# A change to a kernel

A Trainium2 kernel in Tile. Each change is traced through the code before it is run; then its result is given, and at the end why.

## The inputs

From the reference program:

~~~python
D_MODEL = 1024
BATCH = 1
SEQ = 512
DEPTH = 2
CHUNK = 64
N_A = DEPTH // 2
N_B = DEPTH - N_A
HGRN_EXPAND = 128
HGRN_HEADS = D_MODEL // 128
HGRN_FDIM = HGRN_HEADS * HGRN_EXPAND
HGRN_VDIM = D_MODEL // HGRN_HEADS
DIFF_HEADS = D_MODEL // 128
DIFF_HEAD_DIM = D_MODEL // DIFF_HEADS // 2
Q_BLOCK = 128
REL_BUCKETS = 32
REL_MAX_DIST = 128
D_FF = 4 * D_MODEL
EPS = 1e-6
NEG_INF = -1e30
DEPTH_2 = 1
MEM_LEN = 256
ATTN_HEADS = 16
ATTN_KV_HEADS = 4
HEAD_DIM = 64
WINDOW = 128
BLOCK = 128
SSD_EXPAND = 2
D_INNER = SSD_EXPAND * D_MODEL
SSD_HEAD_DIM = 64
SSD_HEADS = D_INNER // SSD_HEAD_DIM
SSD_GROUPS = 8
D_STATE = 128
CONV_K = 5
CHUNK_2 = 128
X_HEADS = 4
X_HEAD_DIM = 128
D_FF_2 = 4 * D_MODEL
Q_W = ATTN_HEADS * HEAD_DIM
KV_W = ATTN_KV_HEADS * HEAD_DIM
BC_W = SSD_GROUPS * D_STATE
XBC_W = D_INNER + 2 * BC_W
DT_W = 2 * SSD_HEADS
GATE_W = 2 * D_MODEL
OFF_K = Q_W
OFF_V = OFF_K + KV_W
OFF_Z = OFF_V + KV_W
OFF_XBC = OFF_Z + D_INNER
OFF_DT = OFF_XBC + XBC_W
def setup_inputs(seed=0):
    out = dict(first_inputs(seed))
    for name, value in second_inputs(seed + 1).items():
        if name != "x":
            out[name + "_2"] = value
    return out
def setup_inputs(seed=0):
    import zlib
    import numpy as np
    out = dict(_drawn_inputs(seed))
    spreads = {}
    factors = {'b_norm_pre': 3.893,
     'norm_mix_2': 7.063,
     'attn_sink_2': 8.0,
     'conv_b_2': 8.0,
     'd_skip_2': 8.0,
     'ssd_norm_2': 8.0,
     'norm_cross_2': 8.0,
     'norm_mem_2': 8.0,
     'norm_ffn_2': 4.789,
     'norm_final_2': 2.932}
    for name, (base, spread) in spreads.items():
        noise = np.random.default_rng([zlib.crc32(name.encode()), seed]).standard_normal(out[name].shape)
        drawn = base * np.exp(spread * noise) if base else spread * noise
        out[name] = __import__('jax').numpy.asarray(drawn.astype(out[name].dtype))
    for name, factor in factors.items():
        out[name] = (out[name] * factor).astype(out[name].dtype)
    return out
~~~

## The kernel

This version passes the check below. Parts that the changes do not touch are left out, as marked.

~~~python
import math
from contextlib import ExitStack
import numpy as np
import concourse.bass as bass
import concourse.tile as tile
from concourse import mybir
F32 = mybir.dt.float32
F32R = mybir.dt.float32r
U8 = mybir.dt.uint8
AF = mybir.ActivationFunctionType
ALU = mybir.AluOpType
AX = mybir.AxisListType
PSUM = bass.MemoryType.PSUM
DRAM = bass.MemoryType.DRAM
P = 128
S = 512
D = 1024
NT = 4
EPS = 1e-6
BIG = 1e30
def shape_constants():
    s = np.arange(P)[:, None]
# ... lines 23 to 26 left out
        same = (s // (2 * b)) == (t // (2 * b))
# ... lines 28 to 48 left out
def vw(ap, off, dims):
    return bass.AP(tensor=ap.tensor, offset=ap.offset + off, ap=[list(ap.ap[0])] + [list(x) for x in dims])
def dr(ap, off, dims):
    return bass.AP(tensor=ap.tensor, offset=ap.offset + off, ap=[list(x) for x in dims])
class Weights:
    def __init__(s, nc, raw_p, spl_p, specs, live, raws):
        s.nc, s.raw_p, s.spl_p, s.specs, s.live, s.raws = nc, raw_p, spl_p, specs, live, raws
        s.half = [(i, j) for i, sp in enumerate(specs) for j in range(s._parts(sp))]
        s.first = []
        n = 0
        for sp in specs:
            s.first.append(n)
            n += s._parts(sp)
        s.first.append(n)
        s.raw, s.hl = {}, {}
        s.n_dma = s.n_spl = s.n_get = 0
    @staticmethod
    def _parts(sp):
        return max(1, sp[1] // 4)
    def _dma(s, q):
# ... lines 69 to 71 left out
        raw = s.raw_p.tile([P, 1024], F32, tag="raw", name="raw")
# ... lines 73 to 82 left out
        s.raw[q] = v
    def _split(s, q):
        i, j = s.half[q]
        name, nk, cols = s.specs[i][:3]
        gain = s.specs[i][3] if len(s.specs[i]) > 3 else None
        w = sum(c[3] for c in cols)
        r = s.raw.pop(q)
        kp = min(4, nk)
        hl = s.spl_p.tile([P, 2, kp * w], F32R, tag="hl", name="hl")
        h = hl[:, 0].rearrange("p (k n) -> p k n", k=kp)
        l = hl[:, 1].rearrange("p (k n) -> p k n", k=kp)
        if gain is None:
            s.nc.scalar.activation(out=h, in_=r, func=AF.Copy)
            eng = s.nc.gpsimd if name in s.on_pool else s.nc.vector
            eng.tensor_tensor(out=l, in0=r, in1=h.bitcast(F32), op=ALU.subtract)
        else:
            for k in range(4):
                g = s.gain(gain, 4 * j + k)
                s.nc.scalar.activation(out=h[:, k], in_=r[:, k], func=AF.Copy, scale=g)
                s.nc.vector.scalar_tensor_tensor(out=l[:, k], in0=r[:, k], scalar=g, in1=h[:, k].bitcast(F32),
                                                 op0=ALU.mult, op1=ALU.subtract)
        s.hl.setdefault(i, []).append((h, l))
    def ahead(s, i):
        n = s.first[-1]
        while s.n_spl < n and s.n_spl < s.first[i] + s.live:
            s._loads()
            s._split(s.n_spl)
            s.n_spl += 1
        s._loads()
    def _loads(s):
        while s.n_dma < s.first[-1] and s.n_dma < s.n_spl + s.raws:
            s._dma(s.n_dma)
            s.n_dma += 1
    def get(s, name, hold=None):
        i = s.n_get
        assert s.specs[i][0] == name, (s.specs[i][0], name)
        s.n_get += 1
        s.ahead(i if hold is None else hold)
        assert len(s.hl[i]) == s._parts(s.specs[i]), name
        r = s.hl.pop(i)
        return [(h[:, k], l[:, k]) for h, l in r for k in range(h.shape[1])]
class Work:
    def __init__(s, t, words):
        s.t, s.words = t, words
        s.phase()
    def phase(s):
        s.pos, s.tags = 0, {}
    def top(s, words, i):
        return s.t[:, s.words - (i + 1) * words:s.words - i * words]
    def get(s, tag, words, bufs=1):
        if tag not in s.tags:
            s.tags[tag] = [s.pos, words, bufs, 0]
            s.pos += words * bufs
            assert s.pos <= s.words, (tag, s.pos, s.words)
        e = s.tags[tag]
        assert e[1] == words and e[2] == bufs
        o = e[0] + (e[3] % bufs) * words
        e[3] += 1
        return s.t[:, o:o + words]
def together(*works, until=None):
    works = list(works)
    while works:
        for w in list(works):
            try:
                mark = next(w)
            except StopIteration:
                mark = until
            if mark == until and (until or w.gi_frame is None):
                works.remove(w)
def body(ctx, tc, I, out, dbg=None, stop=None):
    nc = tc.nc
    dbg = dbg or {}
    pool = lambda name, bufs, **k: ctx.enter_context(tc.tile_pool(name=name, bufs=bufs, **k))
    const = pool("const", 1)
    fix = pool("fix", 1)
    raw_p = pool("raw", 3)
    spl_p = pool("spl", 6)
    sm = pool("sm", 6)
    ps_m = pool("ps_m", 3, space=PSUM)
    ps_s = pool("ps_s", 5, space=PSUM)
    drp = pool("drp", 1, space=DRAM)
    def PM():
        return ps_m.tile([P, 512], F32, tag="m", name="psm")
    def PS():
        return ps_s.tile([P, 512], F32, tag="s", name="pss")
    W = lambda n: I[n]
    awin, kvw, win = I["a_w_in"][0], I["w_kv"], I["w_in_2"][0]
    specs = []
    def ig(j):
        specs.append((f"i{j}", 8, [(awin, 0, 2048 + 256 * j, 256)]))
    def fq(h):
        specs.append((f"fq{h}", 8, [(awin, 0, 1024 + 128 * h, 128), (awin, 0, 128 * h, 128)]))
    def gg(j):
        specs.append((f"g{j}", 8, [(awin, 0, 3072 + 256 * j, 256)]))
    def full(name, ap, c0, n=256, gain=None):
        specs.append((name, 8, [(ap, 0, c0, n)], gain))
    def halfk(name, ap, k0, ncol=4):
        for u in range(ncol):
            specs.append((f"{name}{u}", 4, [(ap, k0, 256 * u, 256)]))
    def mlp_specs(pre, up, down):
        for q in range(4):
            for u in range(4):
                full(f"{pre}up{q}{u}", up, q * 1024 + u * 256)
            if q < 3:
                for u in range(4):
                    specs.append((f"{pre}dn{q}{u}", 8, [(down, q * 8, 256 * u, 256)]))
            else:
                halfk(f"{pre}dn3a", down, 24)
                halfk(f"{pre}dn3b", down, 28)
# ... lines 192 to 208 left out
    OFF_K, OFF_V, OFF_Z, OFF_X, OFF_DT, OFF_G = 1024, 1280, 1536, 3584, 7680, 7744
    wssd = I["w_ssd_branch_2"][0]
    def sxbc(g):
        full(f"sx{g}", win, OFF_X + 256 * g)
        specs.append((f"sbc{g}", 8, [(win, 0, OFF_X + 2048 + 128 * g, 128), (win, 0, OFF_X + 3072 + 128 * g, 128)]))
    def so3(g):
        for u in range(2):
            specs.append((f"so3{g}{u}", 2, [(wssd, 2 * g, 512 * u, 512)]))
    sxbc(0)
    full("dt", win, OFF_DT, 64)
    for g in range(8):
        full(f"sz{g}", win, OFF_Z + 256 * g)
        if g < 7:
            sxbc(g + 1)
        else:
            so3(6)
        if g in (2, 4, 6):
# ... lines 226 to 240 left out
    WT = Weights(nc, raw_p, spl_p, specs, 6, 3)
    WT.on_pool = {"m0up00", "m0up01", "m1up00", "m1up01", "sx0", "sbc0", "xq0", "xq1", "m2up00", "m2up01"}
    h = fix.tile([P, NT, D], F32, name="h")
    ACC = fix.tile([P, NT * D], F32, name="ACC")
    acc = ACC.rearrange("p (t d) -> p t d", t=NT)
    XTh = fix.tile([P, 8, S], F32R, name="XTh")
    XTl = fix.tile([P, 8, S], F32R, name="XTl")
    UAh = fix.tile([P, 4, S], F32R, name="UAh")
    UAl = fix.tile([P, 4, S], F32R, name="UAl")
    ident = const.tile([P, P], F32, name="ident")
# ... lines 251 to 255 left out
    eps = const.tile([P, 1], F32, name="eps")
    nc.vector.memset(eps, EPS)
    one = const.tile([P, 1], F32, name="one")
    nc.vector.memset(one, 1.0)
    masks = const.tile([P, 8, P], U8, name="masks")
    def colof(nm, k):
        c = col[nm] + k
        return COL[:, c:c + 1]
    st = {}
    def open_b():
        st["ctx"] = ExitStack()
        bp = st["ctx"].enter_context(tc.tile_pool(name="bp", bufs=1))
        ev = st["ctx"].enter_context(tc.tile_pool(name="ev", bufs=2))
        st["UBh"] = bp.tile([P, 4, S], F32R, name="UBh")
        st["UBl"] = bp.tile([P, 4, S], F32R, name="UBl")
        st["GP"] = bp.tile([P, D], F32, name="GP")
        st["ev"] = ev
        WW = 8448
        st["wk"] = Work(bp.tile([P, WW], F32, name="WK"), WW)
    open_b()
    ctx.callback(lambda: st["ctx"].close())
    g_first = st["GP"]
    nc.gpsimd.dma_start(g_first, dr(I["a_norm_pre"], 0, [[0, P], [1, D]]))
    def uk(k):
        if k < 4:
            return UAh[:, k], UAl[:, k]
        return st["UBh"][:, k - 4], st["UBl"][:, k - 4]
    def xk(k):
        return XTh[:, k], XTl[:, k]
    def mm3(ps, a, b, first, last):
        nc.tensor.matmul(ps, a[0], b[0], start=first, stop=False)
        nc.tensor.matmul(ps, a[0], b[1], start=False, stop=False)
        nc.tensor.matmul(ps, a[1], b[0], start=False, stop=last)
    def split(dst, src, scale=None):
        hi, lo = dst
        if scale is None:
            nc.scalar.activation(out=hi, in_=src, func=AF.Copy)
            nc.vector.tensor_tensor(out=lo, in0=src, in1=hi.bitcast(F32), op=ALU.subtract)
        else:
            nc.scalar.activation(out=hi, in_=src, func=AF.Copy, scale=scale)
            nc.vector.scalar_tensor_tensor(out=lo, in0=src, scalar=scale, in1=hi.bitcast(F32), op0=ALU.mult, op1=ALU.subtract)
    def rstd(ss, n, width):
        sd = sm.tile([P, 8], F32, tag="sd", name="sd")[:, :width]
        nc.scalar.activation(out=sd, in_=ss, func=AF.Sqrt, scale=1.0 / n, bias=eps)
        r = sm.tile([P, 8], F32, tag="rr", name="rr")[:, :width]
        nc.vector.reciprocal(out=r, in_=sd)
        return r
    def ev_y():
        return st["ev"].tile([P, D], F32, tag="y", name="y")
    def norm_places(first, n):
        top = st["wk"].top
        st["junk"] = top(1024, first)
        ys = [top(1024, first + 1 + i) for i in range(n)]
        st["i"] = 0
        def y():
            st["i"] += 1
            i = st["i"] % (n + 2)
            return ys[i] if i < n else ev_y()
        st["y"] = y
    def ssq(src):
        ss = sm.tile([P, 8], F32, tag="ss", name="ss")[:, :1]
        nc.scalar.activation(out=st["junk"], in_=src, func=AF.Square, accum_out=ss)
        return ss
    def gains(*aps):
        out = []
        for i, ap in enumerate(aps):
            g = st["wk"].top(1024, i)
            nc.gpsimd.dma_start(g, dr(ap, 0, [[0, P], [1, D]]))
            out.append(g)
        return out
    def norm_T(t, src, gain, dst):
        r = rstd(ssq(src), D, 1)
        y = st["y"]()
        if gain is None:
            nc.vector.tensor_scalar(out=y, in0=src, scalar1=r, scalar2=None, op0=ALU.mult)
        else:
            nc.vector.scalar_tensor_tensor(out=y, in0=src, scalar=r, in1=gain, op0=ALU.mult, op1=ALU.mult)
        for kb in range(2):
            ps = PS()
            for j in range(4):
                k = kb * 4 + j
                nc.tensor.transpose(ps[:, j * P:(j + 1) * P], y[:, k * P:(k + 1) * P], ident)
            dh, dl = dst(kb)
            tk = slice(t * P, (t + 1) * P)
            split((dh[:, :, tk], dl[:, :, tk]), ps.rearrange("p (k n) -> p k n", k=4))
    def XB(kb):
        return XTh[:, 4 * kb:4 * kb + 4], XTl[:, 4 * kb:4 * kb + 4]
    def feat(w, src, evac, n_k=8, width=S):
        for n in range(2):
            ps = PM()
            for k in range(n_k):
                wh, wl = w[k]
                c = slice(n * P, (n + 1) * P)
                mm3(ps[:, :width], (wh[:, c], wl[:, c]), src(k), k == 0, k == n_k - 1)
            evac(n, ps[:, :width])
    def feat_first(ws, src, evacs):
        pss = [[(PM if i == 0 else PS)() for n in range(2)] for i, _ in enumerate(ws)]
        for hf in range(2):
            for w, pp in zip(ws, pss):
                for n in range(2):
                    for k in range(8):
# ... lines 357 to 360 left out
                        mm3(pp[n][:, tk], (wh[:, c], wl[:, c]), (xh[:, tk], xl[:, tk]), k == 0, k == 7)
        for pp, ev in zip(pss, evacs):
            for n in range(2):
                ev(n, pp[n])
    def tok(w, src, evac, n_k=8, tiles=NT):
        for t in range(0, tiles, 2):
            ps = PM()
            for j in range(2):
                o = ps[:, j * 256:(j + 1) * 256]
                tk = slice((t + j) * P, (t + j + 1) * P)
                for k in range(n_k):
                    xh, xl = src(k)
                    mm3(o, (xh[:, tk], xl[:, tk]), w[k], k == 0, k == n_k - 1)
            evac(slice(t, t + 2), ps.rearrange("p (a b) -> p a b", a=2))
# ... lines 375 to 389 left out
    def add_to(dst, ps, first):
        if first:
            nc.vector.tensor_copy(out=dst, in_=ps)
        else:
            nc.vector.tensor_tensor(out=dst, in0=ps, in1=dst, op=ALU.add)
    def load_gp(ap):
        nc.scalar.dma_start(st["GP"], dr(ap, 0, [[0, P], [1, D]]))
    def post_norm(t):
        ss = ssq(acc[:, t])
        nc.gpsimd.tensor_tensor(out=acc[:, t], in0=acc[:, t], in1=st["GP"], op=ALU.mult)
        r = rstd(ss, D, 1)
        nc.vector.scalar_tensor_tensor(out=h[:, t], in0=acc[:, t], scalar=r, in1=h[:, t], op0=ALU.mult, op1=ALU.add)
    def dump(name, ap, t):
        if name in dbg:
            nc.sync.dma_start(dbg[name][t * P:(t + 1) * P, :], ap)
    def mlp(pre, post, after):
        wk = st["wk"]
        wk.phase()
        first = {}
        def up_evac(u):
            def f(n, ps):
                i = u * 2 + n
                rl = wk.get("rl", 512, 3)
                nc.scalar.activation(out=rl, in_=ps, func=AF.Relu)
                sq = wk.get("sq", 512, 3)
                nc.vector.tensor_tensor(out=sq, in0=rl, in1=ps, op=ALU.mult)
                split(uk(i), sq)
            return f
        for q in range(4):
            us = 0
            if q == 0:
                i0 = WT.n_get
                ws = [WT.get(f"{pre}up00"), WT.get(f"{pre}up01", hold=i0)]
                feat_first(ws, xk, [up_evac(0), up_evac(1)])
                us = 2
            for u in range(us, 4):
                feat(WT.get(f"{pre}up{q}{u}"), xk, up_evac(u))
            if q < 3:
                for u in range(4):
                    def ev(t, ps, u=u, q=q):
                        if post:
                            add_to(acc[:, t, u * 256:(u + 1) * 256], ps, q == 0)
                        else:
                            add_to(h[:, t, u * 256:(u + 1) * 256], ps, False)
                    tok(WT.get(f"{pre}dn{q}{u}"), uk, ev)
            else:
                dst = acc if post else h
                for u in range(4):
                    tok(WT.get(f"{pre}dn3a{u}"), uk,
                        lambda t, ps, u=u: add_to(dst[:, t, u * 256:(u + 1) * 256], ps, False), n_k=4)
                last_rows(f"{pre}dn3b", lambda k: uk(k + 4),
                          lambda t, up, ps: add_to(dst[:, t, up * 512:(up + 1) * 512], ps, False), after)
    norm_places(0, 2)
    for t in range(NT):
        norm_T(t, h[:, t], g_first, XB)
    load_gp(I["a_norm_post"][0])
    rows = [("a_lb", 0, 8), ("a_gate_norm", 0, 1), ("b_subln", 0, 1), ("ssd_norm_2", 0, 16), ("b_norm_pre", 0, 8),
            ("kv_norm", None, 8)]
    col = {}
    n_rows = sum(r[2] for r in rows)
    ROWS = st["ev"].tile([P, D], F32, tag="y", name="y")[:n_rows, :P]
    o = 0
    for nm, i, n in rows:
        src = I[nm] if i is None else I[nm][i]
        nc.scalar.dma_start(ROWS[o:o + n], src.rearrange("(k p) -> k p", p=P))
        col[nm] = o
        o += n
    COL = const.tile([P, n_rows], F32, name="COL")
    WT.gain = lambda nm, k: COL[:, col[nm] + k:col[nm] + k + 1]
    ps = PS()
    nc.tensor.transpose(ps[:, :n_rows], ROWS, ident[:n_rows, :n_rows])
    nc.scalar.activation(out=COL, in_=ps[:, :n_rows], func=AF.Copy)
    y = st["ev"].tile([P, D], F32, tag="y", name="y")
    nc.scalar.dma_start(y, I["c_masks"].rearrange("p a b -> p (a b)"))
    nc.vector.tensor_copy(out=masks, in_=y.rearrange("p (a b) -> p a b", a=8))
    wk = st["wk"]
    lbt = const.tile([P, 4, 8], F32, name="lbt")
    a0 = COL[:, col["a_lb"]:col["a_lb"] + 8]
    e_, p_, lb, oml = (lbt[:, i] for i in range(4))
    nc.vector.tensor_tensor(out=e_, in0=a0, in1=a0, op=ALU.subtract)
    nc.scalar.activation(out=e_, in_=e_, func=AF.Exp)
    nc.vector.reciprocal(out=p_, in_=e_)
    nc.vector.tensor_tensor(out=p_, in0=e_, in1=p_, op=ALU.mult)
    nc.vector.tensor_tensor(out=lb, in0=p_, in1=p_, op=ALU.subtract)
    nc.vector.tensor_scalar(out=oml, in0=lb, scalar1=-1.0, scalar2=1.0, op0=ALU.mult, op1=ALU.add)
    def tables():
        band = const.tile([P, 384], F32, name="band")
        nc.scalar.dma_start(band, I["c_band"])
        CW = const.tile([P, 192], F32, name="CW")
        ev = st["ev"]
        for i in range(2):
            y = ev.tile([P, D], F32, tag="y", name="y")
            n = 96
            if i == 0:
                nc.scalar.dma_start(y[:n, :P], I["conv_w_2"][0, 0:3].rearrange("j (k p) -> (j k) p", p=P))
            else:
                nc.scalar.dma_start(y[:64, :P], I["conv_w_2"][0, 3:5].rearrange("j (k p) -> (j k) p", p=P))
                nc.scalar.dma_start(y[64:96, :P], I["conv_b_2"][0].rearrange("(k p) -> k p", p=P))
            ps = PS()
            nc.tensor.transpose(ps[:, :n], y[:n, :P], ident[:n, :n])
            nc.scalar.activation(out=CW[:, i * 96:(i + 1) * 96], in_=ps[:, :n], func=AF.Copy)
        dtb = const.tile([64, 1], F32, name="dtb")
        nc.scalar.dma_start(dtb, dr(I["dt_bias_2"], 0, [[1, 64], [1, 1]]))
        Aneg = const.tile([64, 1], F32, name="Aneg")
        nc.scalar.dma_start(Aneg, dr(I["a_log_2"], 0, [[1, 64], [1, 1]]))
        nc.scalar.activation(out=Aneg, in_=Aneg, func=AF.Exp)
        nc.vector.tensor_scalar(out=Aneg, in0=Aneg, scalar1=-1.0, scalar2=None, op0=ALU.mult)
        Dsk = const.tile([P, 32], F32, name="Dsk")
        nc.scalar.dma_start(Dsk, dr(I["d_skip_2"], 0, [[0, P], [1, 32]]))
        sink = const.tile([P, 16], F32, name="sink")
        nc.scalar.dma_start(sink, dr(I["attn_sink_2"], 0, [[0, P], [1, 16]]))
        nsink = const.tile([P, 16], F32, name="nsink")
        nc.vector.tensor_scalar(out=nsink, in0=sink, scalar1=-1.0, scalar2=None, op0=ALU.mult)
        y = ev.tile([P, D], F32, tag="y", name="y")
        nc.scalar.dma_start(y[:, 0:256], dr(I["b_lambda"], 0, [[0, P], [1, 256]]))
        lam4 = const.tile([P, 4], F32, name="lam4")
        for i in range(2):
            nc.vector.scalar_tensor_tensor(out=y[:, 256:320], in0=y[:, i * 128:i * 128 + 64], scalar=1.0, in1=y[:, i * 128 + 64:i * 128 + 128],
                                           op0=ALU.mult, op1=ALU.mult, accum_out=lam4[:, i:i + 1])
        nc.scalar.activation(out=lam4[:, 0:2], in_=lam4[:, 0:2], func=AF.Exp)
        lam_init = 0.8 - 0.6 * math.exp(-0.3)
        mlam, subc = lam4[:, 2:3], lam4[:, 3:4]
        nc.vector.tensor_tensor(out=mlam, in0=lam4[:, 1:2], in1=lam4[:, 0:1], op=ALU.subtract)
        nc.vector.tensor_scalar(out=mlam, in0=mlam, scalar1=-lam_init, scalar2=None, op0=ALU.add)
        nc.vector.tensor_scalar(out=subc, in0=colof("b_subln", 0), scalar1=1.0 - lam_init, scalar2=None, op0=ALU.mult)
        y = ev.tile([P, D], F32, tag="y", name="y")
        nc.scalar.dma_start(y[:32, 0:640], I["c_onehot"])
        nc.scalar.dma_start(y[:32, 640:656], I["rel_bias"])
        biasD = drp.tile([16, 640], F32, name="biasD")
        y2 = ev.tile([P, D], F32, tag="y", name="y")
        for c0, c1 in ((0, 512), (512, 640)):
            ps = PS()
            nc.tensor.matmul(ps[:16, :c1 - c0], y[:32, 640:656], y[:32, c0:c1], start=True, stop=True)
            nc.scalar.activation(out=y2[:16, c0:c1], in_=ps[:16, :c1 - c0], func=AF.Copy)
        nc.scalar.dma_start(biasD, y2[:16, 0:640])
        biasR = drp.tile([16, P * 641], F32, name="biasR")
        for m in range(16):
            nc.gpsimd.dma_start(dr(biasR, m * P * 641, [[641, P], [1, 640]]), dr(biasD, m * 640, [[0, P], [1, 640]]))
        return band, CW, dtb, Aneg, Dsk, sink, nsink, mlam, subc, biasR
    def hgrn_v(j):
        b = (j % 2) * 2048
        return ACC[:, b:b + 1024].rearrange("p (t n) -> p t n", t=NT)
    def hgrn_g(j):
        b = (j % 2) * 2048 + 1024
        return ACC[:, b:b + 1024].rearrange("p (t n) -> p t n", t=NT)
    def hgrn_head(hd, Z, G):
        j, vo = hd // 2, (hd % 2) * P
        v, sg = hgrn_v(j)[:, :, vo:vo + P], hgrn_g(j)[:, :, vo:vo + P]
        F, H = Z[:, 0:512], Z[:, 512:1024]
        PT = wk.get("PT", 512, 2)
        PT4 = PT.rearrange("p (c l) -> p c l", c=4)
        def scores():
            ps = PS()
            for c in range(4):
                tk = slice(c * P, (c + 1) * P)
                nc.tensor.matmul(ps[:, tk], H[:, tk], F[:, tk], start=True, stop=True)
            return ps.rearrange("p (c l) -> p c l", c=4)
        ps = scores()
        yield
        nc.vector.tensor_tensor(out=PT4, in0=ps, in1=vw(ident, 0, [[0, 4], [1, P]]), op=ALU.mult)
        nc.vector.tensor_tensor(out=F, in0=F, in1=G, op=ALU.mult)
        G2 = wk.get("G2", 256, 2)
        cur, oth = G, G2
        PO = st["ev"].tile([P, D], F32, tag="y", name="PO")
        for li, b in enumerate((1, 2, 4, 8, 16, 32, 64, 128)):
            nb = S // (2 * b)
            if b < 128:
                ps = scores()
            else:
                psf = PS()
                for c in range(2):
                    nc.tensor.matmul(psf[:, c * P:(c + 1) * P], H[:, 2 * c * P:(2 * c + 1) * P],
                                     F[:, (2 * c + 1) * P:(2 * c + 2) * P], start=True, stop=True)
            yield
            z = vw(Z, b, [[512 - b, 2], [2 * b, nb], [1, b]])
            g = vw(cur, 0, [[1, 2], [2, nb], [0, b]])
            if b < 128:
                nc.vector.copy_predicated(PT4, vw(masks, li * P, [[0, 4], [1, P]]), ps)
                nc.vector.tensor_tensor(out=z, in0=z, in1=g, op=ALU.mult)
                gg = vw(cur, 0, [[2, nb], [1, 2]])
                nc.vector.tensor_tensor(out=oth[:, :nb], in0=gg[:, :, 0], in1=gg[:, :, 1], op=ALU.mult)
                cur, oth = oth, cur
            else:
                nc.vector.tensor_tensor(out=z, in0=z, in1=g, op=ALU.mult)
                nc.tensor.matmul(psf[:, 256:512], H[:, 0:P], F[:, 256:512], start=True, stop=True)
                ps2 = PS()
                nc.tensor.matmul(ps2[:, 0:256], H[:, P:2 * P], F[:, 256:512], start=True, stop=True)
                nc.scalar.activation(out=PO[:, 0:512], in_=psf, func=AF.Copy)
                nc.scalar.activation(out=PO[:, 512:768], in_=ps2[:, 0:256], func=AF.Copy)
        yield "levels"
        diag = lambda c: PT[:, c * P:(c + 1) * P]
        off = {(0, 1): 0, (2, 3): 128, (0, 2): 256, (0, 3): 384, (1, 2): 512, (1, 3): 640}
        po = PS()
        for t in range(NT):
            for s_ in range(t + 1):
                lh = diag(t) if s_ == t else PO[:, off[s_, t]:off[s_, t] + P]
                nc.tensor.matmul(po[:, t * P:(t + 1) * P], lh, v[:, s_], start=s_ == 0, stop=s_ == t)
        yield
        y = st["ev"].tile([P, D], F32, tag="y", name="y")
        ss = sm.tile([P, 8], F32, tag="ss", name="ss")[:, :4]
        nc.scalar.activation(out=y[:, :512], in_=po, func=AF.Square)
        nc.vector.tensor_reduce(out=ss, in_=y[:, :512].rearrange("p (t n) -> p t n", t=4), axis=AX.X, op=ALU.add)
        r = rstd(ss, P, 4)
        y2 = y[:, 512:1024]
        for t in range(NT):
            nc.vector.scalar_tensor_tensor(out=y2[:, t * P:(t + 1) * P], in0=po[:, t * P:(t + 1) * P], scalar=r[:, t:t + 1],
                                           in1=sg[:, t], op0=ALU.mult, op1=ALU.mult)
        yield
        pt = PS()
        for t in range(NT):
            nc.tensor.transpose(pt[:, t * P:(t + 1) * P], y2[:, t * P:(t + 1) * P], ident)
        split(uk(hd), pt, colof("a_gate_norm", 0))
        yield
    wk.phase()
    for j in range(4):
        v, sg = hgrn_v(j), hgrn_g(j)
        def g_evac(t, ps):
            nc.scalar.activation(out=sg[:, t], in_=ps, func=AF.Sigmoid)
            nc.vector.tensor_tensor(out=sg[:, t], in0=sg[:, t], in1=ps, op=ALU.mult)
        def values_gates():
            tok(WT.get(f"i{j}"), xk, lambda t, ps: nc.scalar.activation(out=v[:, t], in_=ps, func=AF.Copy))
            tok(WT.get(f"g{j}"), xk, g_evac)
        if j == 0:
            values_gates()
        heads = []
        for hh in range(2):
            hd = 2 * j + hh
            Z = wk.get("Z", 1024, 4)
            G = wk.get("G", 512, 4)
            def fq_evac(n, ps):
                if n == 0:
                    H = Z[:, 512:1024]
                    nc.scalar.activation(out=G, in_=ps, func=AF.Sigmoid)
                    nc.scalar.activation(out=H, in_=ps, func=AF.Sigmoid, scale=-1.0)
                    nc.vector.tensor_scalar(out=G, in0=G, scalar1=oml[:, hd:hd + 1], scalar2=lb[:, hd:hd + 1], op0=ALU.mult, op1=ALU.add)
                    nc.vector.tensor_scalar(out=H, in0=H, scalar1=oml[:, hd:hd + 1], scalar2=None, op0=ALU.mult)
                else:
                    F = Z[:, 0:512]
                    nc.scalar.activation(out=F, in_=ps, func=AF.Sigmoid)
                    nc.vector.tensor_tensor(out=F, in0=F, in1=ps, op=ALU.mult)
            feat(WT.get(f"fq{hd}"), xk, fq_evac)
            heads.append(hgrn_head(hd, Z, G))
        if j > 0:
            together(*heads, until="levels")
            values_gates()
        together(*heads)
        if j == 0:
            band, CW, dtb, Aneg, Dsk, sink, nsink, mlam, subc, biasR = tables()
    for u in range(4):
        tok(WT.get(f"aoa{u}"), uk, lambda t, ps: add_to(acc[:, t, u * 256:(u + 1) * 256], ps, True), n_k=4)
    wk.phase()
    gn = gains(I["mlp_norm_pre"][0])
    norm_places(1, 3)
    def after0(t):
        post_norm(t)
        dump("h0", h[:, t], t)
        norm_T(t, h[:, t], gn[0], XB)
    last_rows("aob", lambda k: uk(k + 4), lambda t, up, ps: add_to(acc[:, t, up * 512:(up + 1) * 512], ps, False), after0)
    load_gp(I["mlp_norm_post"][0])
    if stop == "hgrn":
        return
    def after1(t):
        post_norm(t)
        dump("h1", h[:, t], t)
        norm_T(t, h[:, t], None, XB)
    norm_places(0, 3)
    mlp("m0", True, after1)
    if stop == "mlp0":
        return
    wk.phase()
    lam_init = 0.8 - 0.6 * math.exp(-0.3)
    def q_place(n):
        return ACC[:, n * 512:(n + 1) * 512] if n < 6 else st["GP"][:, (n - 6) * 512:(n - 5) * 512]
    def bq_evac(u):
        return lambda n, ps: nc.scalar.activation(out=q_place(2 * u + n), in_=ps, func=AF.Copy, scale=-0.125)
    def diff_head(hd, kT, v, place):
        qT = q_place(hd)
        Gm = []
        for m in range(2):
            G = wk.get("Gm", 512, 4)
            nc.gpsimd.dma_start(G, dr(biasR, (2 * hd + m) * P * 641 + 127, [[640, P], [1, 512]]))
            nc.gpsimd.memset(G[0:64, 448:512], BIG)
            Gm.append(G)
        po = PS()
        se = sm.tile([P, 8], F32, tag="se", name="se")[:, :4]
        mns = [sm.tile([P, 8], F32, tag="mn", name="mn", bufs=10) for i in range(NT)]
        ees = {}
        def weights(i):
            L, mn = (i + 1) * P, mns[i]
            pss = [PS()[:, :L] for m in range(2)]
            for m in range(2):
                r0 = slice(64 * m, 64 * m + 64)
                nc.tensor.matmul(pss[m], qT[r0, i * P:(i + 1) * P], kT[r0, :L], start=True, stop=True)
            ee = ees[i] = place()
            for m in range(2):
                e = ee[:, m * 512:m * 512 + L]
# ... lines 686 to 691 left out
        def values(i):
            L, ee = (i + 1) * P, ees[i]
            nc.vector.scalar_tensor_tensor(out=ee[:, :L], in0=ee[:, 512:512 + L], scalar=mns[i][:, 5:6], in1=ee[:, :L],
                                           op0=ALU.mult, op1=ALU.add)
            pt = PS()
            for j in range(i + 1):
                nc.tensor.transpose(pt[:, j * P:(j + 1) * P], ee[:, j * P:(j + 1) * P], ident)
            PT = wk.get("PT", 512, 2)
            nc.scalar.activation(out=PT[:, :L], in_=pt[:, :L], func=AF.Copy)
            for j in range(i + 1):
                nc.tensor.matmul(po[:, i * P:(i + 1) * P], PT[:, j * P:(j + 1) * P], v[:, j], start=j == 0, stop=j == i)
        for i in range(NT + 1):
            if i < NT:
                weights(i)
                yield
            if i:
                values(i - 1)
                yield
        y = place()
        ss = sm.tile([P, 8], F32, tag="ss", name="ss")[:, :4]
        nc.scalar.activation(out=y[:, :512], in_=po, func=AF.Square)
# ... lines 713 to 715 left out
        r = sm.tile([P, 8], F32, tag="rr", name="rr")[:, :4]
        nc.vector.reciprocal(out=r, in_=ss)
        y2 = y[:, 512:1024]
        for t in range(NT):
            nc.vector.tensor_scalar(out=y2[:, t * P:(t + 1) * P], in0=po[:, t * P:(t + 1) * P], scalar1=r[:, t:t + 1],
                                    scalar2=None, op0=ALU.mult)
        pt = PS()
        for t in range(NT):
            nc.tensor.transpose(pt[:, t * P:(t + 1) * P], y2[:, t * P:(t + 1) * P], ident)
        split(uk(hd), pt, subc)
        yield
    for j in range(4):
        ks = [wk.get("kT", 512, 4) for n in range(2)]
        k_evac = lambda n, ps: nc.scalar.activation(out=ks[n], in_=ps, func=AF.Copy)
        if j == 0:
            ws = [WT.get("bq0"), WT.get("bk0", hold=WT.n_get - 1)]
            feat_first(ws, xk, [bq_evac(0), k_evac])
        else:
            feat(WT.get(f"bq{j}"), xk, bq_evac(j))
            feat(WT.get(f"bk{j}"), xk, k_evac)
        v = wk.get("v", 1024, 2).rearrange("p (t n) -> p t n", t=NT)
        tok(WT.get(f"bv{j}"), xk, lambda t, ps: nc.scalar.activation(out=v[:, t], in_=ps, func=AF.Copy))
        if j < 3:
            spare = ACC[:, 3072:4096]
        else:
            spare = wk.get("v", 1024, 2)
        n_place = [0]
        def place():
            n_place[0] += 1
            return (ev_y, ev_y, lambda: wk.get("ee", 1024), lambda: spare)[n_place[0] % 4]()
        together(*[diff_head(2 * j + n, ks[n], v[:, :, n * P:(n + 1) * P], place) for n in range(2)])
    for u in range(4):
        tok(WT.get(f"boa{u}"), uk, lambda t, ps: add_to(acc[:, t, u * 256:(u + 1) * 256], ps, True), n_k=4)
    wk.phase()
    gn = gains(I["mlp_norm_pre"][1])
    norm_places(1, 3)
    def after2(t):
        if t == 0:
            load_gp(I["b_norm_post"][0])
        post_norm(t)
        dump("h2", h[:, t], t)
        norm_T(t, h[:, t], gn[0], XB)
    last_rows("bob", lambda k: uk(k + 4), lambda t, up, ps: add_to(acc[:, t, up * 512:(up + 1) * 512], ps, False), after2)
    load_gp(I["mlp_norm_post"][1])
    if stop == "diff":
        return
    def after3(t):
        post_norm(t)
        dump("h3", h[:, t], t)
        norm_T(t, h[:, t], gn[0], XB)
# ... lines 766 to 772 left out
    SW = 15616
    wk = Work(st["ctx"].enter_context(tc.tile_pool(name="sp", bufs=1)).tile([P, SW], F32, name="WS"), SW)
    st["wk"] = wk
    def tok64(tag):
        return wk.get(tag, 256).rearrange("p (c h) -> p c h", c=4)
    dtk, nb, dec, wst, ea = (tok64(n) for n in ("dtk", "nb", "dec", "wst", "ea"))
    dlt = wk.get("dlt", 128).rearrange("p (c h) -> p c h", c=4)
    aD = drp.tile([64, 512], F32, name="aD")
    def dt_stage():
        w = WT.get("dt")
        ps = PM()
        for k in range(8):
            mm3(ps[:64], w[k], xk(k), k == 0, k == 7)
        xa, xb = wk.get("x", 1024, 2), wk.get("x", 1024, 2)
        s1, s2, s3, onesr = xa[:64, 0:512], xa[:64, 512:1024], xb[:64, 0:512], xb[:64, 512:1024]
# ... lines 788 to 798 left out
        for c in range(4):
            tk = slice(c * P, (c + 1) * P)
            tot1 = sm.tile([P, 8], F32, tag="ss", name="tot1")[:, :1]
# ... lines 802 to 807 left out
        ps = PS()
        for c in range(4):
            tk = slice(c * P, (c + 1) * P)
            nc.tensor.transpose(ps[:, c * 64:(c + 1) * 64], s1[:, tk], ident[:64, :64])
            nc.tensor.transpose(ps[:, 256 + c * 64:256 + (c + 1) * 64], s3[:, tk], ident[:64, :64])
        nc.scalar.activation(out=dtk, in_=ps[:, 0:256].rearrange("p (c h) -> p c h", c=4), func=AF.Copy)
        atk = wk.get("z", 1024, 2)[:, 0:256].rearrange("p (c h) -> p c h", c=4)
        nc.scalar.activation(out=atk, in_=ps[:, 256:512].rearrange("p (c h) -> p c h", c=4), func=AF.Copy)
        nc.vector.tensor_scalar(out=nb, in0=dtk, scalar1=1e-37, scalar2=None, op0=ALU.max)
        nc.scalar.activation(out=nb, in_=nb, func=AF.Ln)
# ... lines 818 to 821 left out
        ps = PS()
# ... lines 823 to 832 left out
    def conv(dst, ps, ct):
        cw = lambda j: CW[:, j * 32 + ct:j * 32 + ct + 1]
        nc.scalar.activation(out=dst, in_=ps, func=AF.Identity, scale=cw(2), bias=cw(5))
        for j in (0, 1, 3, 4):
            d = j - 2
            o0, o1 = max(0, -d), S - max(0, d)
            nc.vector.scalar_tensor_tensor(out=dst[:, o0:o1], in0=ps[:, o0 + d:o1 + d], scalar=cw(j), in1=dst[:, o0:o1],
                                           op0=ALU.mult, op1=ALU.add)
        nc.scalar.activation(out=dst, in_=dst, func=AF.Silu)
    def bc64(ap):
        return vw(ap, 0, [list(ap.ap[1]), [0, 64]])
    h4 = lambda ap: ap.rearrange("p (h d) -> p h d", h=4)
    class Group:
        def __init__(s, g):
            s.g, s.hs = g, 4 * g
        def feats(s):
            g = s.g
            s.xs = [wk.get("xsT", 512, 2) for n in range(2)]
            s.Bf, s.Cf = wk.get("Bf", 512, 2), wk.get("Cf", 512, 2)
            ex = lambda n, ps: conv(s.xs[n], ps, 2 * g + n)
            eb = lambda n, ps: conv((s.Bf, s.Cf)[n], ps, 16 + 8 * n + g)
            if g == 0:
                ws = [WT.get("sx0"), WT.get("sbc0", hold=WT.n_get - 1)]
                feat_first(ws, xk, [ex, eb])
            else:
                feat(WT.get(f"sx{g}"), xk, ex)
                feat(WT.get(f"sbc{g}"), xk, eb)
        def gate(s):
            s.z = wk.get("z", 1024, 2).rearrange("p (c n) -> p c n", c=4)
            tok(WT.get(f"sz{s.g}"), xk, lambda t, ps: nc.scalar.activation(out=s.z[:, t], in_=ps, func=AF.Silu))
        def turn(s):
            s.x = wk.get("x", 1024, 2).rearrange("p (c n) -> p c n", c=4)
            s.Bt = wk.get("Bt", 512).rearrange("p (c n) -> p c n", c=4)
            for c in range(4):
                tk = slice(c * P, (c + 1) * P)
                ps = PS()
                for n in range(2):
                    nc.tensor.transpose(ps[:, n * P:(n + 1) * P], s.xs[n][:, tk], ident)
                nc.tensor.transpose(ps[:, 256:384], s.Bf[:, tk], ident)
                nc.scalar.activation(out=s.x[:, c], in_=ps[:, 0:256], func=AF.Copy)
                nc.scalar.activation(out=s.Bt[:, c], in_=ps[:, 256:384], func=AF.Copy)
        def step(s, di, c, prev):
            xw = wk.get("xw", 256, 2)
# ... lines 876 to 879 left out
            S_ = wk.get(f"S{di}", 256, 3)
            if prev is None:
                nc.scalar.activation(out=S_, in_=ps[:, 0:256], func=AF.Copy)
            else:
                for q in range(4):
                    sl = slice(q * 64, (q + 1) * 64)
# ... lines 886 to 888 left out
        def decays(s, c):
            g, hs = s.g, s.hs
            ab = s.ab[c] = wk.get("ab", 1024, 4)
            nc.gpsimd.dma_start(ab.rearrange("p (d l) -> p d l", d=8), dr(aD, g * 8 * 512 + c * P, [[0, P], [512, 8], [1, P]]))
            fw, T = h4(ab[:, 0:512]), h4(ab[:, 512:1024])
            nc.vector.tensor_tensor(out=T, in0=T, in1=vw(dlt[:, c, hs:hs + 4], 0, [[1, 4], [0, P]]), op=ALU.add)
            nc.vector.copy_predicated(T, vw(masks, 7 * P, [[0, 4], [1, P]]), fw)
            for q in range(4):
                nc.scalar.activation(out=T[:, q], in_=T[:, q], func=AF.Exp, bias=nb[:, c, hs + q:hs + q + 1])
            nc.vector.tensor_tensor(out=T, in0=T, in1=vw(s.cb, c * P, [[0, 4], [1, P]]), op=ALU.mult)
        def first(s):
# ... lines 900 to 902 left out
            cbd = sm.tile([P, 8], F32, tag="cbd", name="cbd")
# ... lines 904 to 910 left out
            s.sk = sm.tile([P, 4, 4], F32, tag="sk", name="sk", bufs=2)
# ... lines 912 to 920 left out
        def second(s):
            hs = s.hs
            s.ss = sm.tile([P, 8], F32, tag="ss", name="ss")[:, :4]
# ... lines 924 to 945 left out
        def third(s):
            z, g = s.z, s.g
            r = rstd(s.ss, 256, 4)
            pts = [PS(), PS()]
            for c in range(4):
                nc.vector.tensor_scalar(out=z[:, c], in0=z[:, c], scalar1=r[:, c:c + 1], scalar2=None, op0=ALU.mult)
                for n in range(2):
                    nc.tensor.transpose(pts[n][:, c * P:(c + 1) * P], z[:, c, n * P:(n + 1) * P], ident)
            for n in range(2):
                split(uk((2 * g + n) % 4), pts[n], colof("ssd_norm_2", 2 * g + n))
    def ssd_out(i):
        for u in range(4):
            tok(WT.get(f"so{i}{u}"), uk, lambda t, ps: add_to(acc[:, t, u * 256:(u + 1) * 256], ps, i == 0), n_k=4)
    def ssd_out_group(g):
        for u in range(2):
            w = WT.get(f"so3{g}{u}")
            for t in range(NT):
                ps = PM()
                tk = slice(t * P, (t + 1) * P)
                for k in range(2):
                    uh, ul = uk((2 * g + k) % 4)
                    mm3(ps, (uh[:, tk], ul[:, tk]), w[k], k == 0, k == 1)
                add_to(acc[:, t, u * 512:(u + 1) * 512], ps, False)
    G = [Group(g) for g in range(8)]
# ... lines 970 to 972 left out
    for g in range(8):
# ... lines 974 to 976 left out
        if g < 7:
            G[g + 1].feats()
        else:
            ssd_out_group(6)
        if g in (2, 4, 6):
# ... lines 982 to 990 left out
    wk = st["wk"]
# ... lines 992 to 995 left out
    def gk_evac(n, ps):
        nc.scalar.activation(out=kt[n], in_=ps, func=AF.Copy)
        for hf in range(2):
            nc.gpsimd.dma_start(ksw[n][64 * hf:64 * hf + 64], kt[n][64 - 64 * hf:128 - 64 * hf])
    feat(WT.get("gk"), xk, gk_evac)
    v = wk.get("v", 1024).rearrange("p (t n) -> p t n", t=NT)
    tok(WT.get("gv"), xk, lambda t, ps: nc.scalar.activation(out=v[:, t], in_=ps, func=AF.Copy))
    def gqa_pair(i, qT):
        po = PS()
        for p in range(2):
            hq = 2 * i + p
            kv = hq // 4
            kk = (kt if kv % 2 == p else ksw)[kv // 2]
            r0 = slice(64 * p, 64 * p + 64)
            A = st["ev"].tile([P, D], F32, tag="y", name="A")[:, :384]
            nc.vector.tensor_scalar(out=A, in0=band, scalar1=float(2.0 ** (-0.5 * (hq + 1))), scalar2=None, op0=ALU.mult)
            mn = sm.tile([P, 16], F32, tag="mg", name="mg")
# ... lines 1013 to 1029 left out
            for n in range(4):
# ... lines 1031 to 1036 left out
                PT = wk.get("PT", 384, 2)
                nc.scalar.activation(out=PT[:, :wd], in_=pt[:, :wd], func=AF.Copy)
                for j in range(hi - lo):
                    nc.tensor.matmul(po[r0, n * P:(n + 1) * P], v[:, lo + j, kv * 64:(kv + 1) * 64], PT[:, j * P:(j + 1) * P],
                                     start=j == 0, stop=j == hi - lo - 1)
                yield
        split(uk(i), po)
        yield
    for u in range(4):
        qs = [wk.get("qT", 512, 4) for n in range(2)]
        feat(WT.get(f"gq{u}"), xk, lambda n, ps: nc.scalar.activation(out=qs[n], in_=ps, func=AF.Copy, scale=-0.125))
        together(*[gqa_pair(2 * u + n, qs[n]) for n in range(2)])
        def gb_evac(t, ps):
            y = st["ev"].tile([P, D], F32, tag="y", name="y")[:, :512].rearrange("p (a b) -> p a b", a=2)
            nc.scalar.activation(out=y, in_=ps, func=AF.Tanh, scale=0.5)
            a = acc[:, t, u * 256:(u + 1) * 256]
            nc.vector.scalar_tensor_tensor(out=a, in0=y, scalar=1.0, in1=a, op0=ALU.add, op1=ALU.mult)
        tok(WT.get(f"gb{u}"), xk, gb_evac)
    wk.phase()
    ta = wk.get("ta", 4096).rearrange("p (t n) -> p t n", t=NT)
    for u in range(4):
        tok(WT.get(f"ga{u}"), xk,
            lambda t, ps: nc.scalar.activation(out=ta[:, t, u * 256:(u + 1) * 256], in_=ps, func=AF.Tanh, scale=0.5))
    def gate_add(t, c0, n, ps):
        y = st["ev"].tile([P, D], F32, tag="y", name="y")[:, :512]
        if n == 256:
            y = y.rearrange("p (a b) -> p a b", a=2)
        nc.vector.scalar_tensor_tensor(out=y, in0=ta[:, t, c0:c0 + n], scalar=1.0, in1=ps, op0=ALU.add, op1=ALU.mult)
        a = acc[:, t, c0:c0 + n]
        nc.vector.tensor_tensor(out=a, in0=a, in1=y, op=ALU.add)
    for u in range(4):
        tok(WT.get(f"gaa{u}"), uk, lambda t, ps: gate_add(t, u * 256, 256, ps), n_k=4)
    def after_gate(t):
        dump("merged", acc[:, t], t)
        for kb in range(2):
            ps = PS()
            for j in range(4):
                k = kb * 4 + j
                nc.tensor.transpose(ps[:, j * P:(j + 1) * P], acc[:, t, k * P:(k + 1) * P], ident)
            tk = slice(t * P, (t + 1) * P)
            ks = slice(kb * 4, kb * 4 + 4)
            split((XTh[:, ks, tk], XTl[:, ks, tk]), ps.rearrange("p (k n) -> p k n", k=4), 0.5)
# ... lines 1079 to 1089 left out
    KX = wk.get("KX", 1024).rearrange("p (h m) -> p h m", h=4)
    VX = wk.get("VX", 1024).rearrange("p (m n) -> p m n", m=2)
    for u in range(4):
        tok(WT.get(f"woa{u}"), xk, lambda t, ps: add_to(h[:, t, u * 256:(u + 1) * 256], ps, False), n_k=4)
    def after4(t):
        dump("h4", h[:, t], t)
        norm_T(t, h[:, t], gm[1], XB)
    last_rows("wob", lambda k: xk(k + 4), lambda t, up, ps: add_to(h[:, t, up * 512:(up + 1) * 512], ps, False), after4)
    for u in range(2):
        feat(WT.get(f"xk{u}"), mk, lambda n, ps: nc.scalar.activation(out=KX[:, 2 * u + n], in_=ps, func=AF.Copy), width=256)
    for u in range(2):
        tok(WT.get(f"xv{u}"), mk, lambda t, ps: nc.scalar.activation(out=VX[:, t, u * 256:(u + 1) * 256], in_=ps, func=AF.Copy),
            tiles=2)
    if stop == "mix":
        return
    QX = wk.get("QX", 2048).rearrange("p (h t) -> p h t", h=4)
    def xq_evac(u):
        return lambda n, ps: nc.scalar.activation(out=QX[:, 2 * u + n], in_=ps, func=AF.Copy, scale=-(128.0 ** -0.5))
    ws = [WT.get("xq0"), WT.get("xq1", hold=WT.n_get - 1)]
    feat_first(ws, xk, [xq_evac(0), xq_evac(1)])
    for hd in range(4):
        e = wk.get("ex", 1024, 1).rearrange("p (t m) -> p t m", t=4)
        mn = sm.tile([P, 16], F32, tag="mg", name="mg")
        pts = [PS(), PS()]
        for tp in range(2):
            ps = PS()
            for j in range(2):
                t = tp * 2 + j
                nc.tensor.matmul(ps[:, j * 256:(j + 1) * 256], QX[:, hd, t * P:(t + 1) * P], KX[:, hd], start=True, stop=True)
            nc.vector.tensor_reduce(out=mn[:, 2 * tp:2 * tp + 2], in_=ps.rearrange("p (t m) -> p t m", t=2), axis=AX.X, op=ALU.min)
            for j in range(2):
# ... lines 1121 to 1129 left out
        for m in range(2):
            PT = wk.get("PX", 512, 2)
            nc.scalar.activation(out=PT, in_=pts[m], func=AF.Copy)
            nc.tensor.matmul(po, VX[:, m, hd * P:(hd + 1) * P], PT, start=m == 0, stop=m == 1)
        split(uk(hd), po)
    gn = gains(I["norm_ffn_2"][0])
    norm_places(1, 2)
    def after5(t):
        dump("h5", h[:, t], t)
        norm_T(t, h[:, t], gn[0], XB)
    last_rows("xo", uk, lambda t, up, ps: add_to(h[:, t, up * 512:(up + 1) * 512], ps, False), after5)
    load_gp(I["norm_final_2"])
    if stop == "cross":
        return
    def after6(t):
        r = rstd(ssq(h[:, t]), D, 1)
        y = st["y"]()
        nc.vector.scalar_tensor_tensor(out=y, in0=h[:, t], scalar=r, in1=st["GP"], op0=ALU.mult, op1=ALU.mult)
        nc.sync.dma_start(out[0, t * P:(t + 1) * P, :], y)
    norm_places(0, 3)
    mlp("m2", False, after6)
def kernel_body(tc, I, out, dbg=None, stop=None):
    with ExitStack() as ctx:
        body(ctx, tc, I, out, dbg, stop)
_INS = ['x', 'a_norm_pre', 'a_norm_post', 'a_w_in', 'a_lb', 'a_gate_norm', 'a_w_out', 'kv_norm', 'w_kv', 'b_norm_pre',
# ... lines 1155 to 1158 left out
def kernel(**inputs):
# ... lines 1160 to 1164 left out
    arrays, I = {}, {}
    for n, a in host.items():
        arrays[f"in_{n}_dram"] = a
        I[n] = nc.dram_tensor(f"in_{n}_dram", a.shape, mybir.dt.from_np(a.dtype), kind="ExternalInput").ap()
    out = nc.dram_tensor("out_0_dram", (1, S, D), F32, kind="ExternalOutput").ap()
# ... lines 1170 to 1174 left out
~~~

## The check

Each version is built for the chip and then run in the instruction-level simulator with its race detector on. The run must end, and the outputs must be finite and agree with the reference within bounds. A version can fail by a data race, a semaphore race, a deadlock, NaN or inf, wrong values, a read of memory that it has not written, or a refusal by the build. The simulator fills memory that was never written with NaN and refuses most reads of bytes that still belong to an earlier tile. Tile gives a tile its slot at its first write; tiles of one tag take their slots in the order in which the code first writes them, while other ready work may be reordered; a deadlock over slots is found when the kernel is built.

## Change 1, to the kernel above

~~~diff
--- before.py
+++ after.py
@@ -146,8 +146,9 @@
             try:
                 mark = next(w)
             except StopIteration:
-                mark = until
-            if mark == until and (until or w.gi_frame is None):
+                works.remove(w)
+                continue
+            if until and mark == until:
                 works.remove(w)
 def body(ctx, tc, I, out, dbg=None, stop=None):
     nc = tc.nc
@@ -442,7 +443,6 @@
     norm_places(0, 2)
     for t in range(NT):
         norm_T(t, h[:, t], g_first, XB)
-    load_gp(I["a_norm_post"][0])
     rows = [("a_lb", 0, 8), ("a_gate_norm", 0, 1), ("b_subln", 0, 1), ("ssd_norm_2", 0, 16), ("b_norm_pre", 0, 8),
             ("kv_norm", None, 8)]
     col = {}
@@ -476,9 +476,13 @@
         band = const.tile([P, 384], F32, name="band")
         nc.scalar.dma_start(band, I["c_band"])
         CW = const.tile([P, 192], F32, name="CW")
-        ev = st["ev"]
+        n_place = [0]
+        def place():
+            n_place[0] += 1
+            b = 2048 + n_place[0] % 2 * 1024
+            return ACC[:, b:b + 1024]
         for i in range(2):
-            y = ev.tile([P, D], F32, tag="y", name="y")
+            y = place()
             n = 96
             if i == 0:
                 nc.scalar.dma_start(y[:n, :P], I["conv_w_2"][0, 0:3].rearrange("j (k p) -> (j k) p", p=P))
@@ -500,7 +504,7 @@
         nc.scalar.dma_start(sink, dr(I["attn_sink_2"], 0, [[0, P], [1, 16]]))
         nsink = const.tile([P, 16], F32, name="nsink")
         nc.vector.tensor_scalar(out=nsink, in0=sink, scalar1=-1.0, scalar2=None, op0=ALU.mult)
-        y = ev.tile([P, D], F32, tag="y", name="y")
+        y = place()
         nc.scalar.dma_start(y[:, 0:256], dr(I["b_lambda"], 0, [[0, P], [1, 256]]))
         lam4 = const.tile([P, 4], F32, name="lam4")
         for i in range(2):
@@ -512,11 +516,11 @@
         nc.vector.tensor_tensor(out=mlam, in0=lam4[:, 1:2], in1=lam4[:, 0:1], op=ALU.subtract)
         nc.vector.tensor_scalar(out=mlam, in0=mlam, scalar1=-lam_init, scalar2=None, op0=ALU.add)
         nc.vector.tensor_scalar(out=subc, in0=colof("b_subln", 0), scalar1=1.0 - lam_init, scalar2=None, op0=ALU.mult)
-        y = ev.tile([P, D], F32, tag="y", name="y")
+        y = place()
         nc.scalar.dma_start(y[:32, 0:640], I["c_onehot"])
         nc.scalar.dma_start(y[:32, 640:656], I["rel_bias"])
         biasD = drp.tile([16, 640], F32, name="biasD")
-        y2 = ev.tile([P, D], F32, tag="y", name="y")
+        y2 = place()
         for c0, c1 in ((0, 512), (512, 640)):
             ps = PS()
             nc.tensor.matmul(ps[:16, :c1 - c0], y[:32, 640:656], y[:32, c0:c1], start=True, stop=True)
@@ -536,7 +540,7 @@
         j, vo = hd // 2, (hd % 2) * P
         v, sg = hgrn_v(j)[:, :, vo:vo + P], hgrn_g(j)[:, :, vo:vo + P]
         F, H = Z[:, 0:512], Z[:, 512:1024]
-        PT = wk.get("PT", 512, 2)
+        PT = wk.get("PT", 512, 2) if hd % 4 < 2 else st["GP"][:, (hd % 2) * 512:(hd % 2 + 1) * 512]
         PT4 = PT.rearrange("p (c l) -> p c l", c=4)
         def scores():
             ps = PS()
@@ -548,9 +552,8 @@
         yield
         nc.vector.tensor_tensor(out=PT4, in0=ps, in1=vw(ident, 0, [[0, 4], [1, P]]), op=ALU.mult)
         nc.vector.tensor_tensor(out=F, in0=F, in1=G, op=ALU.mult)
-        G2 = wk.get("G2", 256, 2)
+        G2 = wk.get("G2", 256, 4)
         cur, oth = G, G2
-        PO = st["ev"].tile([P, D], F32, tag="y", name="PO")
         for li, b in enumerate((1, 2, 4, 8, 16, 32, 64, 128)):
             nb = S // (2 * b)
             if b < 128:
@@ -573,6 +576,7 @@
                 nc.vector.tensor_tensor(out=z, in0=z, in1=g, op=ALU.mult)
                 nc.tensor.matmul(psf[:, 256:512], H[:, 0:P], F[:, 256:512], start=True, stop=True)
                 ps2 = PS()
+                PO = ev_y()
                 nc.tensor.matmul(ps2[:, 0:256], H[:, P:2 * P], F[:, 256:512], start=True, stop=True)
                 nc.scalar.activation(out=PO[:, 0:512], in_=psf, func=AF.Copy)
                 nc.scalar.activation(out=PO[:, 512:768], in_=ps2[:, 0:256], func=AF.Copy)
@@ -601,16 +605,16 @@
         split(uk(hd), pt, colof("a_gate_norm", 0))
         yield
     wk.phase()
-    for j in range(4):
+    def values_gates(j):
         v, sg = hgrn_v(j), hgrn_g(j)
         def g_evac(t, ps):
             nc.scalar.activation(out=sg[:, t], in_=ps, func=AF.Sigmoid)
             nc.vector.tensor_tensor(out=sg[:, t], in0=sg[:, t], in1=ps, op=ALU.mult)
-        def values_gates():
-            tok(WT.get(f"i{j}"), xk, lambda t, ps: nc.scalar.activation(out=v[:, t], in_=ps, func=AF.Copy))
-            tok(WT.get(f"g{j}"), xk, g_evac)
-        if j == 0:
-            values_gates()
+        tok(WT.get(f"i{j}"), xk, lambda t, ps: nc.scalar.activation(out=v[:, t], in_=ps, func=AF.Copy))
+        tok(WT.get(f"g{j}"), xk, g_evac)
+    values_gates(0)
+    before = []
+    for j in range(4):
         heads = []
         for hh in range(2):
             hd = 2 * j + hh
@@ -629,14 +633,16 @@
                     nc.vector.tensor_tensor(out=F, in0=F, in1=ps, op=ALU.mult)
             feat(WT.get(f"fq{hd}"), xk, fq_evac)
             heads.append(hgrn_head(hd, Z, G))
+        together(*heads, *before, until="levels")
+        before = heads
         if j > 0:
-            together(*heads, until="levels")
-            values_gates()
-        together(*heads)
-        if j == 0:
+            values_gates(j)
+        else:
             band, CW, dtb, Aneg, Dsk, sink, nsink, mlam, subc, biasR = tables()
+    together(*before)
     for u in range(4):
         tok(WT.get(f"aoa{u}"), uk, lambda t, ps: add_to(acc[:, t, u * 256:(u + 1) * 256], ps, True), n_k=4)
+    load_gp(I["a_norm_post"][0])
     wk.phase()
     gn = gains(I["mlp_norm_pre"][0])
     norm_places(1, 3)
~~~

### Trace

1. Hunks in order.
 - `together`: a finished generator is removed at once; a mark removes only if `until` is set.
 - `load_gp(I["a_norm_post"][0])` leaves its place before the ROWS loads and reappears after the `aoa` loop (tile GP, ACT queue).
 - `tables`: five `ev` tiles of tag "y" become halves of ACC columns 2048..4095 through `place()`.
 - `hgrn_head`: PT for hd%4 of 2 or 3 becomes a half of GP; G2 goes from 2 to 4 bufs; PO is taken at the last level through `ev_y()`.
 - `values_gates` becomes a function of j; the tail of the heads of one j now runs interleaved with the levels of the next j's heads; `tables` runs while heads 0 and 1 are suspended.

2. `together`. Old code with `until=None`: StopIteration gave mark None and a frame of None, so the generator was removed; a plain yield kept its frame and stayed. New code gives the same. With `until="levels"`: old code removed on the mark or on the end, as the new code does. A generator already past `yield "levels"` meets only plain yields, so it runs to its end. The loop iterates over `list(works)`, so `works.remove(w)` followed by `continue` skips nothing. Closed: other callers see the same behaviour.

3. Weight order. `WT.get` asserts the spec name. The old sequence was i0, g0, fq0, fq1, then fq2, fq3, i1, g1, and so on. New: `values_gates(0)` before the loop, then fq0, fq1, tables; j=1: fq2, fq3, together, `values_gates(1)`. Same sequence through j=3, then aoa. Heads and tables fetch no weight, so the assert sees equal names.

4. Round-by-round run of j=1. Works are [h2, h3, h0, h1]. Round 1: h2 and h3 issue first scores; h0 and h1 issue their `po` matmuls. Round 2: h2 and h3 begin the levels; h0 and h1 square `po` and build y2. Round 3: h0 and h1 transpose and split. Round 4: h0 and h1 end. h2 and h3 issue one level per round in rounds 2 to 9 and reach "levels" in round 10. j=2 and j=3 repeat this with the next pairs; `together(*before)` ends h6 and h7 before aoa reads `uk`.

5. Do the tails still find their v and gates? `hgrn_v(j)` and `hgrn_g(j)` together take the 2048 columns from (j%2)*2048 on. h0 and h1 read columns 0..2047 in j=1; the next writer of them is `values_gates(2)`, emitted after j=2's together. h2 and h3 need columns 2048..4095, written by `values_gates(1)` after j=1's together and read in j=2. `values_gates(3)` overwrites them after those reads are emitted. h6 and h7 read what `values_gates(3)` wrote. The views are formed early, at the first `next`, but only as addresses. Every write lies after the earlier reader in program order, and Tile makes the waits.

6. `tables` on ACC. `place` gives 3072, 2048 for the two CW loads, 3072 for lambda, 2048 for onehot, 3072 for y2. Could onehot's tile and y2 collide? No: 2048..3071 against 3072..4095. Every read byte has a writer: `y[:96, :128]` is loaded in one DMA, or as rows 0..63 and 64..95; lambda columns 0..255 are loaded and 256..319 are only outputs; rows 0..31 of columns 0..655 are loaded; `y2[:16, 0:640]` is filled by the two ACT copies of 512 and 128. ACC is F32 in SBUF, as the `ev` tiles were, so matmul, transpose and DMA operands stay legal. `lam4` and `mlam` arithmetic is untouched. h0 and h1 hold only columns 0..2047 of ACC. `values_gates(1)` writes 2048..4095 later, after the store to `biasD` and the transposes have read; one ACC tile carries those dependences. No name `ev` is left in the function.

7. The "y" tag with two slots. At the end of j=0, PO0 and PO1 fill both while suspended. A third tile in `tables` would be first written before the readers of PO0; the ACC move takes those tiles away. Does anything else take "y" in that interval? `feat` and `tok` use PM, `values_gates` writes ACC, and the first scores use PS. The sequence is then PO0, PO1, y0, y1, PO2, PO3, y2, y3 and so on. y0 is first written in round 2, after round 1's `po` matmuls, the last readers of PO0. PO2 is written in round 10, after round 3's transposes of y0. Had PO still been taken early and written early the picture would differ, but its first write is `PO[:, 0:512]` at the last level. Program order is a valid slot schedule, so no cycle of waits exists here.

8. PSUM tag "s", five slots. Round 1 leaves four live: scores of h2, h3 and `po` of h0, h1. In round 2, h2 reads its scores before writing the new ones, so at most four remain plus at most one new. y reads `po` in round 2, freeing both; `pt` in round 3 is used within its segment. At the last level h2 and h3 hold `psf`, with one `ps2` each taken after, four at most. At "levels" nothing is held, since `psf` and `ps2` are copied to PO, so `tables` has all five. Closes.

9. PT placement. hd 0, 1 take PT slots 0 and 1; hd 2, 3 take GP columns 0..511 and 512..1023; hd 4, 5 take PT slots 0 and 1 again, in j=2, after h0 and h1 ended in j=1; hd 6, 7 take GP in j=3, after h2 and h3 ended in j=2. Is GP needed for something else then? `g_first` is GP, read by `norm_T` before the heads. The old second content, a_norm_post, is first read in `post_norm` from `after0`. `load_gp` now follows the aoa loop and precedes `last_rows("aob", ...)`; the `po` matmuls of h6 and h7, which read GP, are emitted before it. `last_rows` is left out, but it receives `after0` only at that call. GP is fully written per head by the first `nc.vector.tensor_tensor(out=PT4, ...)` over 4 x 128 columns before `copy_predicated` and the matmuls. Vector writes SBUF and TensorE reads it, both legal.

10. The load on the ACT queue waits for those matmuls. The Trainium skill's big-picture page says engines run in parallel and synchronize only through semaphores; the ACT work that the awaited matmuls need (PO copies and v among it) is all earlier, so ACT is not waiting on its own later instruction.

11. Z, G, G2 and words. Z has four slots, two per j; after "levels" the tail touches only PT, PO, v and sg, so j=2's slots 0 and 1 are free of readers to come. G likewise; G2 has one slot per head of two successive pairs. Sum: Z 4096 + G 2048 + PT 1024 + G2 1024 = 8192, within WW = 8448. G2 ends at 8191 and overlaps `norm_places` areas, whose norm readers and writers are emitted before; `gains` and the new `norm_places` come after the phase.

12. Late binding: `fq_evac` is called inside `feat` in the same trip, so Z, G and hd are right; `values_gates(j)` takes its own j. `wk` is rebound only much later.

13. Weighing. No hunk leaves a hazard in the printed lines. The riskiest access is PT in GP, closed by `load_gp` after the aoa loop and by the alternation hd%4; next is the two-slot "y" tag, closed by `place()` in ACC. The forecast is that the version passes.

Verdict before the run: it passes the check (chance of passing: 91 in 100).

### Result

The version passed the check.

## Why change 1 passed

A near version deadlocked:

~~~text
DeadlockException: Deadlock detected!
Tile y_750 (needed by I-751, InstDMACopy from kernel.py::484) is waiting for a slot of tag 'y' (without tag= or offset=, a tile's tag is its name) of pool 'ev' (bufs=2); all of that tag's slots are held by y_736, y_743.
Tile hl_1939 (needed by I-1940, InstActivation from kernel.py::95) is waiting for a slot of tag 'hl' (without tag= or offset=, a tile's tag is its name) of pool 'spl' (bufs=6); all of that tag's slots are held by hl_1442, hl_1448, hl_1716, hl_1722, hl_1827, hl_1832.
[cut]
~~~

From that version to this one:

~~~diff
--- before.py
+++ after.py
@@ -477,7 +477,11 @@
         nc.scalar.dma_start(band, I["c_band"])
         CW = const.tile([P, 192], F32, name="CW")
-        ev = st["ev"]
+        n_place = [0]
+        def place():
+            n_place[0] += 1
+            b = 2048 + n_place[0] % 2 * 1024
+            return ACC[:, b:b + 1024]
         for i in range(2):
-            y = ev.tile([P, D], F32, tag="y", name="y")
+            y = place()
             n = 96
             if i == 0:
@@ -501,5 +505,5 @@
         nsink = const.tile([P, 16], F32, name="nsink")
         nc.vector.tensor_scalar(out=nsink, in0=sink, scalar1=-1.0, scalar2=None, op0=ALU.mult)
-        y = ev.tile([P, D], F32, tag="y", name="y")
+        y = place()
         nc.scalar.dma_start(y[:, 0:256], dr(I["b_lambda"], 0, [[0, P], [1, 256]]))
         lam4 = const.tile([P, 4], F32, name="lam4")
@@ -513,9 +517,9 @@
         nc.vector.tensor_scalar(out=mlam, in0=mlam, scalar1=-lam_init, scalar2=None, op0=ALU.add)
         nc.vector.tensor_scalar(out=subc, in0=colof("b_subln", 0), scalar1=1.0 - lam_init, scalar2=None, op0=ALU.mult)
-        y = ev.tile([P, D], F32, tag="y", name="y")
+        y = place()
         nc.scalar.dma_start(y[:32, 0:640], I["c_onehot"])
         nc.scalar.dma_start(y[:32, 640:656], I["rel_bias"])
         biasD = drp.tile([16, 640], F32, name="biasD")
-        y2 = ev.tile([P, D], F32, tag="y", name="y")
+        y2 = place()
         for c0, c1 in ((0, 512), (512, 640)):
             ps = PS()
~~~

The riskiest point is the two-slot tag "y" of pool `ev` while `tables()` runs. After `together(*heads, *before, until="levels")` in trip j=0, heads 0 and 1 are suspended past their last level. Each has written its own `PO = ev_y()`, and those tiles are read only by the `po` matmuls, which are now emitted in trip j=1, after `tables()`. Both slots therefore stay held throughout `tables()`.

The near version still took its scratch there with `ev.tile([P, D], F32, tag="y", name="y")`. Its message fits: `y_750`, first written by an `InstDMACopy`, waits while `y_736` and `y_743`, likely the two PO tiles, hold both slots. The slots could come free only through the `po` matmuls. Those write `po = PS()`, a tile of tag "s" that stands in code order after the `ps = PS()` tiles of `tables()`, whose first transpose reads the blocked scratch; tiles of one tag are first written in code order, so the `po` matmuls could not go ahead. The wait on `hl` is likely downstream.

This version takes the scratch from `place()`, `ACC[:, b:b + 1024]` with b of 3072 or 2048. Those columns need no slot. They are idle then: `hgrn_v(0)` and `hgrn_g(0)` occupy 0 to 2047, and `values_gates(1)` writes 2048 to 4095 only after `tables()`, in code order that Tile turns into waits. The deciding rule comes from the stated slot behaviour and the message.

On a chip. No chip run of this version is shown, and a pass in the simulator leaves that open.

The trace in hindsight. The forecast was right. Step 7 decided it: PO0 and PO1 fill both "y" slots while suspended, and the ACC move takes the `tables` tiles away; the near run confirms that. Step 6 supplied the other half, that the ACC columns are free and filled before use.

Step 11's "G2 ends at 8191 and overlaps `norm_places` areas" holds: the order of first `get` is Z, G, PT, G2, so G2 takes 7168 to 8191 and overlaps the junk area, from 7424 on, and the y area at 6400 to 7423. 

Step 9 leaned on the left-out `last_rows`. The pass settles the doubt over PSUM slots, since a deadlock over slots is found when the kernel is built; it settles the doubt over GP for the simulator only.

To carry over. When generators are left suspended across other code, count the tiles each still holds per tag, and check that the code run in between asks for no slot of a tag already full.
